# A change to a kernel

A Trainium2 kernel in raw Bass. Each change is traced through the code before it is run; then its result is given, and at the end why.

## The inputs

From the reference program:

~~~python
D_MODEL = 1024
BATCH = 1
SEQ = 256
DEPTH = 2
HEAD_DIM = 64
POOL_WIDTH = D_MODEL // 4
POOL_WINDOWS = (2, 4, 8, 16)
N_POOL_GROUPS = len(POOL_WINDOWS)
POOL_GROUP_DIM = POOL_WIDTH // N_POOL_GROUPS
CONV_WIDTH = (3 * D_MODEL) // 8
CONV_KERNEL = 31
SGU_WIDTH = D_MODEL - POOL_WIDTH - CONV_WIDTH
SGU_HEADS = SGU_WIDTH // HEAD_DIM
CHUNK = 128
D_MIX = POOL_WIDTH + CONV_WIDTH + SGU_WIDTH
D_IN = POOL_WIDTH + 2 * CONV_WIDTH + 2 * SGU_WIDTH
D_FF = ((8 * D_MODEL // 3 + 127) // 128) * 128
N_EXPERTS = 8
TOP_K = 2
D_FF_EXPERT = 7 * D_MODEL // 2
N_MOD = 6
EPS = 1e-6
CTX_LEN = 256
GRID_W = 64
HG_WIDTH = D_MODEL // 2
HG_DIM = 128
HG_HEADS = HG_WIDTH // HG_DIM
CHUNK_2 = 64
DA_WIDTH = D_MODEL // 4
DA_HEADS = 4
DA_V = DA_WIDTH // DA_HEADS
DA_QK = DA_V // 2
DA_QK_WIDTH = DA_HEADS * 2 * DA_QK
Q_BLOCK = 128
ROPE_THETA = 10000.0
ROPE_AXIS_DIM = DA_QK // 2
FT_WIDTH = D_MODEL // 4
FT_GROUPS = 4
MIX_WIDTH = HG_WIDTH + DA_WIDTH + FT_WIDTH
def setup_inputs(seed=0):
    out = dict(first_inputs(seed))
    for name, value in second_inputs(seed + 1).items():
        if name != "x":
            out[name + "_2"] = value
    return out
def setup_inputs(seed=0):
    import zlib
    import numpy as np
    out = dict(_drawn_inputs(seed))
    spreads = {}
    factors = {'conv_b': 5.903,
     'conv_ln_b': 4.011,
     'router_b': 4.011,
     'norm_g_2': 3.037,
     'hg_lb_logits_2': 8.0,
     'hg_onorm_2': 8.0,
     'da_subln_2': 8.0}
    for name, (base, spread) in spreads.items():
        noise = np.random.default_rng([zlib.crc32(name.encode()), seed]).standard_normal(out[name].shape)
        drawn = base * np.exp(spread * noise) if base else spread * noise
        out[name] = __import__('jax').numpy.asarray(drawn.astype(out[name].dtype))
    for name, factor in factors.items():
        out[name] = (out[name] * factor).astype(out[name].dtype)
    return out
~~~

## The kernel

This version passes the check below. Parts that the changes do not touch are left out, as marked.

~~~python
import math
from contextlib import ExitStack
import numpy as np
import concourse.bass as bass
from concourse import mybir
ALU = mybir.AluOpType
ACT = mybir.ActivationFunctionType
F32 = mybir.dt.float32
U8 = mybir.dt.uint8
I32 = mybir.dt.int32
AX_X = mybir.AxisListType.X
P = 128
D = 1024
KC = D // P
# ... lines 15 to 29 left out
SLOTS = 4
HG = 512
HEADS = 4
# ... lines 33 to 41 left out
    def up(self, sem, by=1):
        s = id(sem)
        if self.it is None:
            self.n[s] = self.n.get(s, 0) + by
            return self.n[s]
        assert s in self.per, sem
        self.k[s] = self.k.get(s, 0) + by
        return self.it * self.per[s] + (self.n.get(s, 0) + self.k[s])
# ... lines 50 to 82 left out
def ff_at(kc, g):
    s, i = divmod(kc, 8)
# ... lines 85 to 91 left out
    for lv in range(STRIP_LEVEL, LEVELS):
# ... lines 93 to 130 left out
def program(nc, a, out, stages):
    ctx = ExitStack()
    with ctx:
# ... lines 134 to 137 left out
        ring = [sb(f"weights{j}", [P, KC, 512]) for j in range(SLOTS)]
        x = sb("x", [P, 4, D])
        hT = sb("hT", [P, KC, 512])
# ... lines 141 to 200 left out
        moe_ring = ring + [view(4096 * j, KC, 512) for j in range(3)]
        hT_flat = hT[:, :, :].rearrange("p k t -> p (k t)")
# ... lines 203 to 230 left out
        qT_of = {2: view(8192, HEADS, 4 * P), 3: view(8192, HEADS, TX * P)}
# ... lines 232 to 237 left out
        state = part(mix_flat, 1024, 2, HEADS, P)
# ... lines 239 to 259 left out
        psum = ctx.enter_context(nc.psum_tensor("banks", [P, 8, 512], F32))
# ... lines 261 to 282 left out
        proj = sem("proj_ready")
# ... lines 284 to 348 left out
        def freed_of(L):
            return freed if L < 2 else freed2
# ... lines 351 to 380 left out
        in_copied = sem("in_copied")
# ... lines 382 to 392 left out
        attn_o_sb = sem("attn_o_sb")
        head_ss = sem("head_ss")
        out_normed = sem("out_normed")
        out_turned = sem("out_turned")
        out_copied = sem("out_copied")
        gates_turned = [sem(f"gates_turned{d}") for d in range(2)]
        gates_T = [sem(f"gates_T{d}") for d in range(2)]
        gates_used = [sem(f"gates_used{d}") for d in range(2)]
        level_qk = [sem(f"level_qk{d}") for d in range(2)]
        level_ps = [sem(f"level_ps{d}") for d in range(2)]
        level_put = [sem(f"level_put{d}") for d in range(2)]
        far_scores = [sem(f"far_scores{d}") for d in range(2)]
        kd_turned = [sem(f"kd_turned{d}") for d in range(2)]
        kd_ready = [sem(f"kd_ready{d}") for d in range(2)]
        state_ps = [sem(f"state_ps{d}") for d in range(2)]
        state_done = [sem(f"state_done{d}") for d in range(2)]
        scan_o = [sem(f"scan_o{d}") for d in range(2)]
        o_added = [sem(f"o_added{d}") for d in range(2)]
        SCAN = [(2, 3), (3, 2), (0, 1), (1, 0)]
        LAST = 3
        FIRST = {2: 0, 3: 1, 0: 0, 1: 1}
        MX, NMX, DEN, RDEN, LAM, HS = 24, 26, 28, 30, 32, 36
        def out_bank(L, n, t):
            return (4, 0, 2, 6)[t] + n if L >= 2 and T_OUT[L] == 4 else (4, 6)[t] + n if L >= 2 else ((0, 1), (6, 2))[t][n]
        def down_bank(T, n, t):
            return ((4, 5, 0, 1), (2, 3, 4, 5))[n][t] if T == 4 else 2 + 2 * n + t
        def o_tile(t):
            return f_tok[:, t, FIRST[t], :]
        def o_bank(d):
            return psum[:, d, :]
        def turn_bank(d):
            return psum[:, 2 + d, :]
        def level_bank(d, lv):
            return psum[:, 4 + lv % 2, 256 * d:256 * (d + 1)]
        def gates_before(W):
# ... lines 428 to 433 stand in the diff
            return (n % 2, n // 2) if n < 2 * T_OUT[L] else None
        def start_x(L):
            return sum(2 * T_OUT[m] for m in stages if m < L) + (TX if L >= 2 else 0)
        block = ctx.enter_context(nc.Block())
        ada = [a["ada_w"][l].rearrange("(p k) n -> p k n", k=KC) for l in range(2)] + \
              [a["w_mod_2"][l].rearrange("(p k) n -> p k n", k=KC) for l in range(2)]
        w_in1 = [a["w_in"][l].rearrange("(k p) n -> p k n", p=P) for l in range(2)]
        w_out1 = [a["w_out"][l].rearrange("(k p) n -> p k n", p=P) for l in range(2)]
        w_in2 = [a["w_in_2"][l].rearrange("(k p) n -> p k n", p=P) for l in range(2)]
        w_out2 = [a["w_out_2"][l].rearrange("(k p) n -> p k n", p=P) for l in range(2)]
        ffn_gate = a["ffn_w_gate"][0].rearrange("(k p) n -> p k n", p=P)
        ffn_up = a["ffn_w_up"][0].rearrange("(k p) n -> p k n", p=P)
        ffn_down = a["ffn_w_down"][0].rearrange("(k p) n -> p k n", p=P)
        ffn2_in = [a["w_ffn_in_2"][l].rearrange("(k p) n -> p k n", p=P) for l in range(2)]
        ffn2_down = [a["w_ffn_out_2"][l].rearrange("(k p) n -> p k n", p=P) for l in range(2)]
        moe_gate = a["moe_w_gate"][0].rearrange("e (k p) n -> e p k n", p=P)
        moe_up = a["moe_w_up"][0].rearrange("e (k p) n -> e p k n", p=P)
        moe_down = a["moe_w_down"][0].rearrange("e (k p) n -> e p k n", p=P)
        C1_COLS = [(256, 384), (640, 384), (0, 256), (1408, 384), (1024, 384)]
        C2_COLS = [2560, 3072, 1536, 2048, 512, 0, 1024]
        DOWN = [(n, kb) for n in range(2) for kb in range(3)]
        T_IN = [2, 2, 4, 4]
        T_OUT = [2, 2, 4, 2]
        slot_k1024 = [w.rearrange("p k n -> p (k n)").rearrange("p (k n) -> p k n", n=D)
                      for w in [r[:, :, :] for r in ring] + moe_ring[SLOTS:]]
        slot_k2048 = [r[:, :, :].rearrange("p k n -> p (k n)").rearrange("p (k n) -> p k n", n=2048) for r in ring]
        slot_wide = [w.rearrange("p k n -> p (k n)").rearrange("p (k h n) -> p k h n", h=2, n=D) for w in slot_k1024]
        slot_gu = [w.rearrange("p k (h n) -> p k h n", h=2) for w in slot_k1024]
        @block.sync
        def _(sp):
            c = Count()
            L = 0
            def const_in(dst, src, sem):
                sp.dma_start(dst, src).then_inc(sem, 16)
                loaded[id(sem)] = loaded.get(id(sem), 0) + 16
            def const(dst, src, sem=late_in):
                const_in(dst, src, sem)
            def claim(j, it=0, step=0):
                frd = freed_of(L)[j]
# ... lines 473 to 478 left out
            def plain(src):
# ... lines 480 to 482 left out
                for lo, hi in ((0, h), (h, k)):
                    sp.dma_start(ring[j][:, lo:hi, 0:src.shape[2]], src[:, lo:hi, :]).then_inc(landed_of(L)[j], 16)
                c.up(freed_of(L)[j])
            def mods(loads):
                for M, n in loads:
                    j, (g, r) = next_slot(), divmod(n, 4)
# ... lines 489 to 492 left out
                    c.up(freed_of(L)[j])
            def ffn(gate, up, down):
                with_gu, with_down = mods_of_ffn(L)
                for b in range(11):
# ... lines 497 to 502 left out
                    sp.dma_start(ring[j][:, :, 0:GU], gate[:, :, b * GU:(b + 1) * GU]).then_inc(landed_of(L)[j], 16)
                    sp.dma_start(ring[j][:, :, GU:512], up[:, :, b * GU:(b + 1) * GU]).then_inc(landed_of(L)[j], 16)
                    c.up(freed_of(L)[j])
# ... lines 506 to 509 left out
            def moe(batch):
                def expert(e):
                    for s in range(21):
# ... lines 513 to 516 left out
                        if s < 12:
                            u, quarter = divmod(s, 4)
# ... lines 519 to 522 left out
                        elif s < 14:
                            half = s - 12
                            for h, w in enumerate((moe_gate, moe_up)):
                                sp.dma_start(slot_gu[j][:, :, h, :],
                                             w[bass.ds(e, 1), :, 4 * half:4 * half + 4, 3 * D:FFE])\
# ... lines 528 to 543 left out
                for j in range(7):
                    c.up(freed_of(L)[j], 3 * E_)
# ... lines 546 to 629 left out
        def banks(lo, n=1):
# ... lines 631 to 634 left out
        def _(pe):
            c = Count()
            owed = []
            def tag(ins):
                if owed:
                    ins.then_inc(owed.pop(0), 1)
                return ins
            def pay(bank):
                while owed:
# ... lines 644 to 647 left out
            def take(L):
                g = int(L >= 2)
                j = turns[g] % SLOTS
                turns[g] += 1
                pe.wait_ge(landed_of(L)[j], c.up(landed_of(L)[j], 32))
                return j
            def mods_load(L, r, bank):
                j = take(L)
# ... lines 656 to 666 left out
                owed.append(freed_of(L)[j])
# ... lines 668 to 696 left out
            def project_T(L, chunks, T, place, sem):
                j = take(L)
                for ch in range(chunks):
                    for k in range(KC):
                        mm = pe.matmul(place(ch), ring[j][:, k, ch * P:(ch + 1) * P], hT[:, k, 0:T * P],
# ... lines 702 to 705 left out
                owed.append(freed_of(L)[j])
            def project(L, j, w, tiles, place, sem):
                for t in tiles:
                    for k in range(KC):
                        mm = pe.matmul(place(t), hT[:, k, t * P:(t + 1) * P], ring[j][:, k, 0:w],
# ... lines 711 to 714 left out
                owed.append(freed_of(L)[j])
            def mixer1(L):
                project_T(L, CC, TX, lambda ch: psum[:, ch // 2, (ch % 2) * SEQ:(ch % 2 + 1) * SEQ], proj)
                project_T(L, CC, TX, lambda ch: psum[:, 2 + ch // 2, (ch % 2) * SEQ:(ch % 2 + 1) * SEQ], proj)
                project(L, take(L), POOL_W, range(TX), lambda t: psum[:, 6, t * POOL_W:(t + 1) * POOL_W], pool_in)
                M, groups = mods_of_mixer(L)
                v_slot = take(L)
                mods_load(L, 0, 7)
                project(L, v_slot, SGU_W, range(TX), lambda t: psum[:, 4 + t, 0:SGU_W], proj)
                pe.wait_ge(glu_done, c.up(glu_done))
                project_T(L, CC, TX, lambda ch: psum[:, ch // 2, (ch % 2) * SEQ:(ch % 2 + 1) * SEQ], proj)
# ... lines 726 to 775 left out
            def out_proj1(L):
                w = [take(L), take(L)]
                def rows(t, n, ks):
                    for k in ks:
                        mm = pe.matmul(psum[:, out_bank(L, n, t), :], mixT[:, k, t * P:(t + 1) * P], ring[w[n]][:, k, :],
# ... lines 781 to 805 left out
                owed.append(freed_of(L)[w[0]])
                turn_tile(0, 4)
                rows(1, 1, conv).then_inc(w_out_done, 1)
                owed.append(freed_of(L)[w[1]])
                tile_in()
            def out_proj(L):
                j = [take(L), take(L)]
                for t in range(T_OUT[L]):
                    for n in range(2):
                        for k in range(KC):
                            mm = pe.matmul(psum[:, out_bank(L, n, t), :], mixT[:, k, t * P:(t + 1) * P], ring[j[n]][:, k, :],
# ... lines 817 to 824 left out
                        if t == T_OUT[L] - 1:
                            owed.append(freed_of(L)[j[n]])
                tile_in()
            def mixer2(L):
                W = T_OUT[L]
                units = [(t, h) for t in range(W) for h in range(HEADS)]
                tiles = [0]
                def tile_bank():
                    n = tiles[0]
                    tiles[0] += 1
                    if n >= 2:
                        pe.wait_ge(in_copied, c.up(in_copied))
# ... lines 837 to 870 left out
                def tile(j, t, turned=None):
                    dst = tile_bank()
                    for k in range(KC):
                        mm = pe.matmul(dst, hT[:, k, t * P:(t + 1) * P], ring[j][:, k, :],
# ... lines 875 to 881 left out
                    mm.then_inc(proj, 1)
                def fourier(half, n):
                    dst = tile_bank()
                    s, lo = n // 2, 256 + (n % 2) * P
                    for t in range(TX):
                        if half:
                            mm = pe.matmul(dst[:, 0:SEQ], dft_ch[:, t, :], fu[:, t * SEQ:(t + 1) * SEQ],
                                           start=(t == 0), stop=(t == TX - 1))
                        else:
                            mm = pe.matmul(dst, dvft[:, 2 * s + t, lo:lo + P], dft_tok[:, t, :],
                                           start=(t == 0), stop=(t == TX - 1))
                    mm.then_inc(proj, 1)
                j = [take(L)]
                for n, (b, t) in enumerate(FIRST_TILES[L]):
                    if b == len(j):
                        j.append(take(L))
                    if n in ((1, 3, 4) if L == 2 else (2,)):
                        tile_in()
                    tile(j[b], t, TURNED_IN[L].get(n))
                    if (b, t) == [at for at in FIRST_TILES[L] if at[0] == b][-1]:
                        owed.append(freed_of(L)[j[b]])
                pe.wait_ge(roped, c.up(roped))
                for ch in range(4):
                    for t in range(4):
                        tr = transpose(psum[:, 2 + ch, t * P:(t + 1) * P], dqk[:, t, ch * P:(ch + 1) * P])
                tr.then_inc(dqk_turned, 1)
                for d in range(2):
                    j = take(L)
                    for t in range(4):
                        n = 4 * d + t
                        tile(j, t)
                        attention(n)
                        if fourier_step(L, n):
                            if n == 0:
                                pe.wait_ge(params2_in, PAR2[L])
                            fourier(*fourier_step(L, n))
                    owed.append(freed_of(L)[j])
                j = take(L)
                for t in range(4):
# ... lines 921 to 928 stand in the diff
                                       start=(k == 0), stop=(k == KC - 1))
                        if k < KC - 1:
# ... lines 931 to 937 stand in the diff
                attention(16)
                attention(17)
# ... lines 940 to 945 stand in the diff
                        return
                    first = 2 * (len(of) * n + of.index(lv))
                    for at in (first, first + 1):
                        i, k = divmod(at, KC)
                        if k == 0 and i >= 2:
                            pe.wait_ge(in_copied, c.up(in_copied))
                        t = gates_before(W) + i
                        mm = pe.matmul(gate_bank(i), hT[:, k, t * P:(t + 1) * P], ring[gate_slot][:, k, :],
                                       start=(k == 0), stop=(k == KC - 1))
                        if k == KC - 1:
                            mm.then_inc(proj, 1)
                            if i == within - 1:
                                owed.append(freed_of(L)[gate_slot])
                qT = qT_of[L]
                def turn_gates(n):
                    for d, t in enumerate(SCAN[n]):
                        if n:
                            pe.wait_ge(gates_T[d], c.up(gates_T[d]))
                        if n >= 2:
                            pe.wait_ge(state_done[d], c.up(state_done[d]))
                        for h in range(HEADS):
                            tr = transpose(turn_bank(d)[:, h * P:(h + 1) * P], f_tok[:, t, d, h * P:(h + 1) * P])
                            if h < HEADS - 1:
                                tag(tr)
                        tr.then_inc(gates_turned[d], 1)
                def near(d, dst, k, q):
                    for h in range(HEADS):
                        for b in range(4):
                            at = slice(h * P + STRIP * b, h * P + STRIP * (b + 1))
                            mm = pe.matmul(dst[STRIP * b:STRIP * (b + 1), h * STRIP:(h + 1) * STRIP], k[:, at], q(at),
                                           start=True, stop=True)
                    return mm
                def level(n, d, lv):
                    t = SCAN[n][d]
                    dst, k, q = level_bank(d, lv), k_dec[:, n % 2, d, :], q_dec[:, n % 2, d, :]
                    pe.wait_ge(level_qk[d], c.up(level_qk[d]))
                    if lv == LEVELS - 1:
# ... lines 983 to 985 left out
                        near(d, dst[:, HEADS * STRIP:], k, lambda at: qT[:, at.start // P, t * P + at.start % P:t * P + at.start % P + STRIP])
                    if lv >= STRIP_LEVEL:
                        mm = near(d, dst, k, lambda at: q[:, at])
                    else:
                        m = P >> (lv + 1)
                        for h in range(HEADS):
# ... lines 992 to 997 left out
                def turn_keys(n, d, decayed):
                    pe.wait_ge(gates_T[d], c.at(gates_T[d]) + 1)
                    pe.wait_ge(level_qk[d], decayed)
                    for h in range(HEADS):
                        tr = transpose(turn_bank(d)[:, h * P:(h + 1) * P], k_dec[:, n % 2, d, h * P:(h + 1) * P])
                    tr.then_inc(kd_turned[d], 1)
                def new_state(n, d):
                    t = SCAN[n][d]
                    pe.wait_ge(kd_ready[d], c.up(kd_ready[d]))
                    for h in range(HEADS):
# ... lines 1008 to 1010 left out
                def outputs(n, d):
# ... lines 1012 to 1018 left out
                        pe.wait_ge(o_added[d], c.up(o_added[d]))
                    for h in range(HEADS):
                        at = slice(h * P, (h + 1) * P)
                        if n:
                            tag(pe.matmul(o_bank(d)[:, at], q_dec[:, n % 2, d, at], state[:, d, h, :], start=True, stop=False))
                        mm = pe.matmul(o_bank(d)[:, at], scores[:, n % 2, d, at], v_tok[:, t, at], start=(n == 0), stop=True)
                    mm.then_inc(scan_o[d], 1)
                if L == 3:
                    pe.wait_ge(forget_ready, c.up(forget_ready, 8))
                turn_gates(0)
                pe.wait_ge(attn_o_sb, c.up(attn_o_sb))
                for t in range(W):
                    pe.wait_ge(out_normed, c.up(out_normed))
                    if t >= 2:
                        pe.wait_ge(out_copied, c.up(out_copied))
                    for j in range(2):
                        tr = transpose(psum[:, 6 + t % 2, j * P:(j + 1) * P], od_tok[:, t, j * P:(j + 1) * P])
                    tr.then_inc(out_turned, 1)
                for n, step in enumerate(SCAN):
                    decayed = [c.up(sem) if n else 0 for sem in level_qk]
                    for lv in reversed(range(LEVELS)):
                        for d in range(2):
                            if step[d] < W:
                                level(n, d, lv)
                        for d in range(2):
                            if n and lv == 6:
                                turn_keys(n - 1, d, decayed[d])
                            if n and lv == 5:
                                new_state(n - 1, d)
                            if n and lv == 4 - d:
                                if SCAN[n - 1][d] < W:
                                    outputs(n - 1, d)
                                else:
                                    c.up(level_put[d], LEVELS - 1)
                        if n < LAST and lv == 1:
# ... lines 1054 to 1059 stand in the diff
                    outputs(LAST, d)
                pe.wait_ge(in_copied, c.up(in_copied, 2))
                for s in range(W // 2):
                    spread((6, 2)[s], diag_mix[:, s, :, :])
                for d in range(2):
                    pe.wait_ge(o_added[d], c.up(o_added[d]))
                for t in range(W):
                    pe.wait_ge(out_normed, c.up(out_normed))
                    if t >= 2:
                        pe.wait_ge(out_copied, c.up(out_copied))
                    for h in range(HEADS):
                        tr = transpose(psum[:, 4 + t % 2, h * P:(h + 1) * P], o_tile(t)[:, h * P:(h + 1) * P])
                    tr.then_inc(out_turned, 1)
                pe.wait_ge(out_copied, c.up(out_copied, 2))
                pe.wait_ge(gate_ready, c.up(gate_ready, W // 2))
            def ffn(L, T):
                ffT, _ = ff_space(T)
                with_gu, with_down = mods_of_ffn(L)
                waiting = []
                def ride(loads):
                    for M, n in loads:
                        mods_load(L, n % 4, 6)
                        if n % 4 == 3:
                            waiting.append((M, n // 4))
                def turn_waiting():
                    while waiting:
                        mods_turn(*waiting.pop(0), 7)
                _, hb_tok = cover_space(T)
                hidden = c.at(hb_done)
                js = [take(L) for _ in range(cover_loads(T))]
                for n, (b, t) in enumerate(cover_tiles(T)):
                    if t == T - 1 and b == 0:
                        tile_in()
                    for k in range(KC):
                        mm = pe.matmul(psum[:, n, :], hT[:, k, t * P:(t + 1) * P], ring[js[b]][:, k, :],
                                       start=(k == 0), stop=(k == KC - 1))
# ... lines 1096 to 1100 left out
                    if t == T - 1:
                        owed.append(freed_of(L)[js[b]])
# ... lines 1103 to 1105 left out
                for b in range(len(js), 11):
                    j = take(L)
                    for cc in range(2):
# ... lines 1109 to 1114 left out
                        for half, dst in enumerate(ff_banks(u, T)):
                            lo = half * GU + cc * P
                            for k in range(KC):
                                mm = pe.matmul(dst, ring[j][:, k, lo:lo + P], hT[:, k, 0:T * P],
# ... lines 1119 to 1132 left out
                    owed.append(freed_of(L)[j])
# ... lines 1134 to 1145 left out
                for s, (n, kb) in enumerate(DOWN):
                    j = take(L)
# ... lines 1148 to 1150 left out
                    for t in range(T):
# ... lines 1152 to 1156 left out
                        for k in range(kn):
                            mm = pe.matmul(psum[:, bank, :], ffT[:, 8 * kb + k, t * P:(t + 1) * P], ring[j][:, k, :],
# ... lines 1159 to 1171 left out
                    owed.append(freed_of(L)[j])
# ... lines 1173 to 1180 left out
            def route_logits(t):
                for k in range(KC):
                    mm = pe.matmul(psum[:, 0, t * E_:(t + 1) * E_], hT[:, k, t * P:(t + 1) * P], router[:, k, :],
# ... lines 1184 to 1220 left out
            def moe(batch):
# ... lines 1222 to 1224 left out
                def expert(first=False, last=False):
# ... lines 1226 to 1230 left out
                    def gate_up(r):
# ... lines 1232 to 1234 left out
                        for k in range(KC):
# ... lines 1236 to 1245 left out
                            if g == GROUPS - 1:
                                if k == KC - 1:
                                    owed.append(freed[n % 7])
# ... lines 1249 to 1251 left out
                    def down(s):
# ... lines 1253 to 1268 left out
                        else:
                            mm.then_inc(ex_y_done, 1)
                            owed.append(freed[j])
# ... lines 1272 to 1357 left out
        def _(act):
# ... lines 1359 to 1396 left out
            def norm_copy(L, i, t, bank):
                act.wait_ge(xn_turned, c.up(xn_turned))
                s = t // TX if L >= 2 else 0
                for k in range(KC // 2, KC):
                    ins = act.activation(hT[:, k, t * P:(t + 1) * P], psum[:, bank + 1, (k - 4) * P:(k - 3) * P],
# ... lines 1402 to 1416 left out
            def mixer1(L):
                act.wait_ge(proj, c.up(proj, 2))
# ... lines 1419 to 1425 left out
                act.wait_ge(proj, c.up(proj, 3))
# ... lines 1427 to 1453 left out
                for ch in range(CC):
                    g, b = 96 + 10 + 3 * L + ch, 96 + 16 + 3 * L + ch
                    ins = act.activation(mixT[:, 2 + ch, 0:SEQ], conv_y[:, ch, :], ACT.Silu,
# ... lines 1457 to 1460 left out
            def mixer2(L):
                W = T_OUT[L]
                units = W * HEADS
                def copied(dst, f):
                    act.wait_ge(proj, c.up(proj))
                    act.activation(dst, psum[:, tiles[0] % 2, 0:dst.shape[1]], f).then_inc(in_copied, 1)
                    tiles[0] += 1
                def attention(u):
                    if 0 <= u - 1 < units:
                        act.wait_ge(attn_wT, c.up(attn_wT))
                        n = 4 if (u - 1) // HEADS < TX else 2
                        act.activation(wT[:, (u - 1) % 2, 0:n, :].rearrange("p k q -> p (k q)"),
                                       psum[:, 6, 0:n * P], ACT.Copy).then_inc(attn_wT_sb, 1)
                    if u < units:
                        act.wait_ge(attn_max, c.up(attn_max))
                        N = 512 if u // HEADS < TX else SEQ
                        for m in range(2):
                            ins = act.activation(probs[:, m, 0:N], psum[:, 2 + 2 * (u % 2) + m, 0:N], ACT.Exp,
                                                 bias=st[:, NMX + m:NMX + m + 1], scale=ATT_SCALE,
                                                 accum_out=st[:, DEN + m:DEN + m + 1])
                        ins.then_inc(attn_exp, 1)
                    if 2 <= u < units + 2 and (u - 2) % HEADS == HEADS - 1:
                        act.wait_ge(attn_o, c.up(attn_o, HEADS))
                        act.activation(od_tok[:, (u - 2) // HEADS, :], psum[:, 7, 0:256], ACT.Copy).then_inc(attn_o_sb, 1)
                tiles = [0]
                for n, (b, t) in enumerate(FIRST_TILES[L]):
                    if n in TURNED_IN[L]:
                        norm_copy(L, 0, TURNED_IN[L][n], 6 if L == 3 else 4)
                    copied((dqk, dvft)[b][:, t, :], ACT.Copy)
                act.wait_ge(dqk_turned, c.up(dqk_turned))
                for ch in range(4):
                    ins = act.activation(dqkT[:, ch, :], psum[:, 2 + ch, :], ACT.Copy)
                ins.then_inc(dqkT_ready, 1)
                act.wait_ge(lam_in, c.up(lam_in))
                act.activation(st[:, LAM:LAM + 2], st[:, LAM:LAM + 2], ACT.Exp).then_inc(lam_exp, 1)
                for d in range(2):
                    for t in range(4):
                        n = 4 * d + t
                        copied(f_tok[:, t, d, :], ACT.Sigmoid)
                        attention(n)
                        if fourier_step(L, n):
                            half, f = fourier_step(L, n)
                            copied(mixT[:, 6 + f % 2, (f // 2) * SEQ:(f // 2 + 1) * SEQ] if half else fu, ACT.Copy)
# ... lines 1504 to 1510 stand in the diff
                for t in range(gates_before(W)):
                    copied(g_tok[:, t, :], ACT.Silu)
                attention(17)
                def heads_root(width):
                    act.wait_ge(head_ss, c.up(head_ss))
                    act.activation(st[:, HS:HS + 4 * W], st[:, HS:HS + 4 * W], ACT.Sqrt, bias=eps[:, :], scale=1.0 / width)\
                        .then_inc(root_ready, 1)
                def heads_out(n, lo, bank):
                    for t in range(W):
                        act.wait_ge(out_turned, c.up(out_turned))
                        act.activation(mixT[:, lo:lo + n, t * P:(t + 1) * P],
                                       psum[:, bank + t % 2, 0:n * P].rearrange("p (c t) -> p c t", c=n), ACT.Copy)\
                            .then_inc(out_copied, 1)
                heads_root(64)
                heads = lambda ap: ap.rearrange("p (h n) -> p h n", h=HEADS)
                def gates(n):
                    for d in range(2):
                        act.wait_ge(gates_turned[d], c.up(gates_turned[d]))
                        if n:
                            act.wait_ge(gates_used[d], c.up(gates_used[d]))
                        act.activation(f_T[:, d, :], turn_bank(d), ACT.Copy)
                        act.activation(k_dec[:, n % 2, d, :], turn_bank(d), ACT.Identity, bias=ones[:, 0:1], scale=-1.0)\
                            .then_inc(gates_T[d], 1)
                gates(0)
                heads_out(2, 4, 6)
                for n, step in enumerate(SCAN):
                    if n:
                        for d in range(2):
                            act.wait_ge(kd_turned[d], c.up(kd_turned[d]))
                            act.activation(kd_tok[:, d, :], turn_bank(d), ACT.Copy).then_inc(kd_ready[d], 1)
                    for d in range(2):
                        if step[d] < W:
                            act.wait_ge(level_put[d], c.up(level_put[d], LEVELS - STRIP_LEVEL))
                            for b in range(4):
                                r = slice(STRIP * b, STRIP * (b + 1))
                                ins = act.activation(heads(scores[r, n % 2, d, :])[:, :, r], near_scores[r, n % 2, d, :]
                                                     .rearrange("p (h n) -> p h n", h=HEADS), ACT.Copy)
                            ins.then_inc(far_scores[d], 1)
                            c.up(level_put[d], STRIP_LEVEL)
                        else:
                            c.up(level_put[d], LEVELS - 1)
                    for lv in (1, 0):
                        if n < LAST and lv == 0:
                            gates(n + 1)
                        for d in range(2):
                            if step[d] < W:
                                act.wait_ge(level_ps[d], c.up(level_ps[d], LEVELS - 1 if lv else 1))
                                if d == 0:
                                    act.wait_ge(level_ps[1], c.at(level_ps[1]) + (LEVELS - 1 if lv else 1))
                                m = P >> (lv + 1)
                                for b in range(1 << lv):
                                    key, query = 2 * m * b + m * d, 2 * m * b + m * (1 - d)
                                    ins = act.activation(
                                        heads(scores[key:key + m, n % 2, d, :])[:, :, query:query + m],
# ... lines 1565 to 1570 stand in the diff
                for d in range(2):
                    c.up(gates_used[d])
                for s in range(W // 2):
                    copy_gate(s, (6, 2)[s])
                heads_root(P)
                heads_out(4, 0, 4)
                out_norm(L)
            def ffn(L, T):
                ffT, sg = ff_space(T)
                sg_tok, _ = cover_space(T)
                with_gu, with_down = mods_of_ffn(L)
                for n in range(4):
                    if n == cover_turn(T):
                        norm_copy(L, 1, T - 1, 4)
                    act.wait_ge(gu_done, c.up(gu_done))
                    act.activation(sg_tok[:, n, :], psum[:, n, 0:GU], ACT.Silu).then_inc(silu_done, 1)
                loads = cover_loads(T)
                for b in range(11):
                    if (L, b) == (2, 7):
                        act.wait_ge(bounds_exp_in, 1)
                        act.activation(bounds, bounds, ACT.Exp).then_inc(bounds_exp, 1)
                    for u in (2 * b, 2 * b + 1) if b >= loads else ():
                        act.wait_ge(gu_done, c.up(gu_done))
                        act.activation(sg[:, u % 2, :], ff_banks(u, T)[0], ACT.Silu).then_inc(silu_done, 1)
                    if b == loads:
                        act.wait_ge(cover_turned, c.up(cover_turned))
                        act.activation(arena[:, 0:1024], psum[:, 4:6, :].rearrange("p b n -> p (b n)"), ACT.Copy)\
                            .then_inc(cover_copied, 1)
                    for _, n in with_gu[b]:
                        if n % 4 == 3:
                            copy_rows(6)
                    if 0 <= b - loads < max(T // 2, 1):
                        copy_gate(b - loads, 4)
                for loads in with_down:
                    for _, n in loads:
# ... lines 1606 to 1625 left out
            def moe(batch):
# ... lines 1627 to 1633 left out
                def expert(last=False):
                    for r in range(ROUNDS):
                        act.wait_ge(gu_done_e, c.up(gu_done_e))
                        w = round_of(r)[2]
                        act.activation(ex_sg[:, r % 2, 0:w], psum[:, r % 2, 0:w], ACT.Silu).then_inc(silu_done_e, 1)
# ... lines 1639 to 1656 left out
            act.activation(cond[:, :, 0:3], cond_raw[:, :, :].rearrange("p n k -> p k n"), ACT.Silu).then_inc(cond_ready, 1)
# ... lines 1658 to 1691 left out
        def _(dve):
# ... lines 1693 to 1744 left out
            def norm_copy(L, i, t, bank):
                dve.wait_ge(xn_turned, c.up(xn_turned))
                s = t // TX if L >= 2 else 0
                for k in range(KC // 2):
                    ins = TS(hT[:, k, t * P:(t + 1) * P], psum[:, bank, k * P:(k + 1) * P],
# ... lines 1750 to 1784 left out
            def mixer1(L):
                dve.wait_ge(proj, c.up(proj, 2))
# ... lines 1787 to 1806 left out
                for t in range(TX):
                    dve.wait_ge(proj, c.up(proj))
# ... lines 1809 to 1811 left out
                c.up(proj)
# ... lines 1813 to 1856 left out
            def mixer2(L):
                W = T_OUT[L]
                X = lambda ap: ap.rearrange("p (o n) -> p o n", o=1)
                copied = c.at(in_copied)
                c.up(in_copied, len(FIRST_TILES[L]))
                for t in range(TX):
                    dve.wait_ge(in_copied, copied + FIRST_TILES[L].index((0, t)) + 1)
# ... lines 1864 to 1893 left out
                def attention_max(u):
                    N = 512 if u // HEADS < TX else SEQ
                    dve.wait_ge(attn_scores, c.up(attn_scores))
                    lo = 2 + 2 * (u % 2)
                    link(dve.reduce_max(st[:, MX:MX + 2], psum[:, lo:lo + 2, 0:N], AX_X))
                    TS(st[:, NMX:NMX + 2], st[:, MX:MX + 2], -ATT_SCALE, None, ALU.mult).then_inc(attn_max, 1)
                def attention_weights(u):
                    N = 512 if u // HEADS < TX else SEQ
                    dve.wait_ge(attn_exp, c.up(attn_exp))
                    link(dve.reciprocal(st[:, RDEN:RDEN + 2], st[:, DEN:DEN + 2]))
                    link(TT(st[:, RDEN + 1:RDEN + 2], st[:, RDEN + 1:RDEN + 2], st[:, LAM + 2:LAM + 3], ALU.mult))
                    link(TS(weights[:, u % 2, 0:N], probs[:, 0, 0:N], st[:, RDEN:RDEN + 1], None, ALU.mult))
                    STT(weights[:, u % 2, 0:N], probs[:, 1, 0:N], st[:, RDEN + 1:RDEN + 2], weights[:, u % 2, 0:N],
                        ALU.mult, ALU.add).then_inc(attn_w, 1)
                four = lambda ap: ap.rearrange("p (h n) -> p h n", h=HEADS)
                def head_squares(t, tok, tmp):
                    link(TT(tmp, tok, tok, ALU.mult))
                    ins = dve.reduce_sum(st[:, HS + 4 * t:HS + 4 * t + 4], four(tmp), AX_X)
                    if t == W - 1:
                        ins.then_inc(head_ss, 1)
                    else:
                        link(ins)
                def attention_squares(t):
                    dve.wait_ge(attn_o_sb, c.up(attn_o_sb))
                    head_squares(t, od_tok[:, t, :], od_square)
                units = W * HEADS
                for n in range(16):
                    if n < units:
                        attention_max(n)
                    if n < 8:
                        if L == 3:
                            dve.wait_ge(in_copied, c.at(in_copied) + 1)
                            forget(n // 4, n % 4)
                        c.up(in_copied)
                        if fourier_step(L, n):
                            c.up(in_copied)
                    if n < units:
# ... lines 1931 to 1937 stand in the diff
                    for t in range(W):
                        r = st[:, HS + 4 * t:HS + 4 * t + 4].rearrange("p (h o) -> p h o", o=1).to_broadcast((P, HEADS, width))
                        o = four(tok(t))
                        link(TT(o, o, r, ALU.mult))
                        ins = TT(o, o, X(gain).to_broadcast((P, HEADS, width)), ALU.mult)
                        if times is not None:
                            link(ins)
                            ins = TT(tok(t), tok(t), times[:, t, :], ALU.mult)
                        ins.then_inc(out_normed, 1)
# ... lines 1947 to 1952 stand in the diff
                near = lambda ap: ap.rearrange("p (h n) -> p h n", h=HEADS)
                def products(d, m):
                    if m == 1:
                        return f_T[:, d, :]
# ... lines 1957 to 1962 stand in the diff
                            TT(heads(q_dec[:, n % 2, d, :]), qT[:, :, t * P:(t + 1) * P], heads(f_T[:, d, :]), ALU.mult)\
                                .then_inc(level_qk[d], 1)
                def whole(n, d):
                    lo = HG - 8 + 4 * (n % 2)
                    return block_prod[:, d, lo:lo + HEADS]
                def level(n, d, lv):
                    m = P >> (lv + 1)
                    pairs = HG // (2 * m)
                    want = SCAN[n][d] < W
                    to, of = 1 - d, d
                    if want:
                        dve.wait_ge(level_ps[d], c.up(level_ps[d]))
                    if lv == LEVELS - 2 and not want:
                        dve.wait_ge(gates_used[d], c.at(gates_used[d]))
                    elif lv < LEVELS - 1:
                        dve.wait_ge(level_put[d], c.at(level_put[d]))
                    g = products(d, m).rearrange("p (n two o) -> p n two o", two=2, o=1)
                    blocks = lambda ap: ap.rearrange("p (n two m) -> p n two m", two=2, m=m)
                    if want:
                        q = blocks(q_dec[:, n % 2, d, :])[:, :, to, :]
                        TT(q, q, g[:, :, of, :].to_broadcast((P, pairs, m)), ALU.mult)
                    k = blocks(k_dec[:, n % 2, d, :])[:, :, of, :]
                    ins = TT(k, k, g[:, :, to, :].to_broadcast((P, pairs, m)), ALU.mult)
                    if want or lv == 0:
                        ins.then_inc(level_qk[d], 1)
                    dst = whole(n, d) if lv == 0 else products(d, 2 * m)
                    ins = TT(dst.rearrange("p (n o) -> p n o", o=1), g[:, :, 0, :], g[:, :, 1, :], ALU.mult)
                    if lv == LEVELS - 1:
                        ins.then_inc(gates_used[d], 1)
                    if want and lv >= STRIP_LEVEL:
                        s = near(near_scores[:, n % 2, d, :])
                        ps = level_bank(d, lv)
                        if lv == LEVELS - 1:
                            diag = eye[:, :].rearrange("p (o n) -> p o n", o=1).to_broadcast((P, HEADS, STRIP))
                            if d == 0:
                                dve.wait_ge(level_ps[1], c.at(level_ps[1]) + 1)
# ... lines 1999 to 2001 left out
                        mask = X(masks[:, d, lv - STRIP_LEVEL, :]).to_broadcast((P, HEADS, STRIP))
# ... lines 2003 to 2009 left out
                def update_state(n, d):
                    dve.wait_ge(state_ps[d], c.up(state_ps[d]))
                    for h in range(HEADS):
# ... lines 2013 to 2046 left out
                dve.wait_ge(in_copied, c.at(in_copied))
# ... lines 2048 to 2053 left out
            def ffn(L, T):
# ... lines 2055 to 2078 left out
                for u in range(2 * cover_loads(T), FFC):
                    if L == 2 and u in (12, 16, 18):
                        lower_bounds((12, 16, 18).index(u))
# ... lines 2082 to 2296 left out
~~~

## The check

Each version is built for the chip and then run in the instruction-level simulator with its race detector on. The run must end, and the outputs must be finite and agree with the reference within bounds. A version can fail by a data race, a semaphore race, a deadlock, NaN or inf, wrong values, a read of memory that it has not written, or a refusal by the build. The simulator fills memory that was never written with NaN and refuses most reads of bytes that still belong to an earlier tile.

## Change 1, to the kernel above

~~~diff
--- before.py
+++ after.py
@@ -428,6 +428,8 @@
             return 1 if W == 4 else 0
         def gate_bank(i):
             return psum[:, 6 + i % 2, :]
+        def query_bank(h):
+            return psum[:, 4 + h // 2, 256 * (h % 2):256 * (h % 2 + 1)]
         def gates_within(n, W):
             return (n + 1) * (W - gates_before(W)) // 4
         def fourier_step(L, n):
@@ -921,8 +923,8 @@
                     tile(j, t)
                     attention(8 + t)
                 owed.append(freed_of(L)[j])
-                j = take(L)
-                for h in range(HEADS):
+                query_slot = j = take(L)
+                for h in range(HEADS) if W == 4 else ():
                     dst = tile_bank()[:, 0:W * P]
                     for k in range(KC):
                         mm = pe.matmul(dst, ring[j][:, k, h * P:(h + 1) * P], hT[:, k, 0:W * P],
@@ -931,7 +933,8 @@
                             tag(mm)
                     mm.then_inc(proj, 1)
                     attention(12 + h)
-                owed.append(freed_of(L)[j])
+                if W == 4:
+                    owed.append(freed_of(L)[j])
                 gate_slot = take(L)
                 for t in range(gates_before(W)):
                     tile(gate_slot, t)
@@ -940,6 +943,18 @@
                 pe.wait_ge(in_copied, c.up(in_copied, 2))
                 pay(0)
                 within = W - gates_before(W)
+                def query_part(n, lv):
+                    if W == 4 or n > 1 or lv not in (5, 4, 3, 1):
+                        return
+                    h, half = divmod(4 * n + (5, 4, 3, 1).index(lv), 2)
+                    for k in range(4 * half, 4 * half + 4):
+                        mm = pe.matmul(query_bank(h), ring[query_slot][:, k, h * P:(h + 1) * P], hT[:, k, 0:W * P],
+                                       start=(k == 0), stop=(k == KC - 1))
+                    if half and h % 2:
+                        mm.then_inc(proj, 1)
+                        c.up(in_copied)
+                    if (h, half) == (HEADS - 1, 1):
+                        owed.append(freed_of(L)[query_slot])
                 def gate_part(n, lv):
                     of = (2, 1, 0) if within == 3 else (2, 0)
                     if lv not in of:
@@ -1054,6 +1069,7 @@
                             turn_gates(n + 1)
                         if n == 0 and lv == 2:
                             pe.wait_ge(out_copied, c.up(out_copied, 2))
+                        query_part(n, lv)
                         gate_part(n, lv)
                 for d in range(2):
                     c.up(gates_T[d])
@@ -1504,7 +1520,7 @@
                 for t in range(4):
                     copied(v_tok[:, t, :], ACT.Copy)
                     attention(8 + t)
-                for h in range(HEADS):
+                for h in range(HEADS) if W == 4 else ():
                     copied(qT_of[L][:, h, :], ACT.Silu)
                     attention(12 + h)
                 attention(16)
@@ -1565,6 +1581,10 @@
                                         level_bank(d, lv)[key:key + m, 0:HEADS * m].rearrange("p (h n) -> p h n", h=HEADS),
                                         ACT.Copy)
                                 ins.then_inc(far_scores[d], 1)
+                    if W == 2 and n < 2:
+                        act.wait_ge(proj, c.up(proj))
+                        act.activation(qT_of[L][:, 2 * n:2 * n + 2, :].rearrange("p h t -> p (h t)"), psum[:, 4 + n, :], ACT.Silu)                            .then_inc(in_copied, 1)
+                        c.up(in_copied)
                     for i in range(gates_within(n - 1, W), gates_within(n, W)):
                         act.wait_ge(proj, c.up(proj))
                         act.activation(g_tok[:, gates_before(W) + i, :], gate_bank(i), ACT.Silu).then_inc(in_copied, 1)
@@ -1931,7 +1951,7 @@
                         attention_weights(n)
                     if n % HEADS == HEADS - 1 and 1 <= n // HEADS < W:
                         attention_squares(n // HEADS - 1)
-                c.up(in_copied, 8)
+                c.up(in_copied, 8 if W == 4 else 4)
                 def head_norm(tok, width, gain, times):
                     dve.wait_ge(root_ready, c.up(root_ready))
                     link(dve.reciprocal(st[:, HS:HS + 4 * W], st[:, HS:HS + 4 * W]))
@@ -1947,6 +1967,7 @@
                 attention_squares(W - 1)
                 head_norm(lambda t: od_tok[:, t, :], 64, subln, None)
                 dve.wait_ge(in_copied, c.at(in_copied))
+                queries_in = c.up(in_copied, 2) if W == 2 else 0
                 c.up(in_copied, W)
                 qT = qT_of[L]
                 heads = lambda ap: ap.rearrange("p (h n) -> p h n", h=HEADS)
@@ -1957,6 +1978,8 @@
                     lo = HG - 2 * HG // m
                     return block_prod[:, d, lo:lo + HG // m]
                 def start_pair(n):
+                    if W == 2 and n == 2:
+                        dve.wait_ge(in_copied, queries_in)
                     for d, t in enumerate(SCAN[n]):
                         dve.wait_ge(gates_T[d], c.up(gates_T[d]))
                         if t < W:
~~~

### Trace

1. Hunks in order.
 - `query_bank(h)`: PSUM bank 4 + h//2, column half h%2.
 - PE: for W == 2 the query loop and its `attention(12 + h)` calls vanish; the slot is kept as `query_slot` and not owed at once.
 - PE: `query_part(n, lv)` does half a head (4 k steps) per call, with proj increments and an `in_copied` count.
 - PE: the call sits before `gate_part`.
 - ACT: the query copies and `attention(12 + h)` vanish for W == 2.
 - ACT: in scan steps 0 and 1, one Silu of a whole bank into two heads of `qT`, incrementing `in_copied`.
 - DVE: the skip of `in_copied` goes from 8 to 4; `queries_in` is base + 2; `start_pair(2)` waits for it.

2. Scope. `T_OUT = [2, 2, 4, 2]`, so only L = 3 has W = 2. For L = 2 each conditional takes the old branch: `query_part` returns on `W == 4`, DVE still counts 8, `queries_in` is 0 and unused.

3. Trips of `query_part`. Here lv runs 6 to 0.
 - n = 0: lv 5, 4, 3, 1 give (h, half) = (0,0), (0,1), (1,0), (1,1).
 - n = 1: the same levels give (2,0), (2,1), (3,0), (3,1).
 - k runs 0..3, then 4..7, so each head gets all eight k.
 - proj rises at n=0 lv=1 (bank 4 full) and n=1 lv=1 (bank 5 full).

4. Does splitting an accumulation, with two heads in one bank, lose sums? `start=(k == 0)` of head 1 clears the written-bits of bank 4. The Trainium skill's PSUM page says such a clear drops bits, not data, and hurts only a group still open. Head 0 has finished k = 7 before head 1 starts, so nothing adds to it later. Between the halves, `gate_part` writes bank 6 or 7 and turns write banks 2 and 3: other zero regions. The sums hold.

5. Are banks 4 and 5 free at n=0 lv=5? The last earlier users are the attention scores of odd units, `2 + 2 * (u % 2) + m`, u = 7. DVE takes the maximum and ACT the Exp before the weights and output of that unit. PE waits `attn_o_sb` before the scan loop, which follows the outputs of all heads; that in turn follows Exp of u = 7. The out-norm transposes use banks 6 and 7. `level` writes 4 and 5 only where `step[d] < W`; steps 0 and 1 have t = 2, 3, so it is not called. `new_state`'s lines are left out; `turn_gates` waiting on `state_done` for n >= 2 fits banks 2 and 3.

6. Does ACT's read of bank 4 meet a PE write? PE goes on to bank 5 at n=1 while ACT may still read bank 4: different banks. PE next writes bank 4 in `level(2, d, 6)` and bank 5 in `level(2, d, 5)`. Both wait `level_qk[d]`; the first such count for step 2 comes from DVE's `start_pair(2)`, issued after `dve.wait_ge(in_copied, queries_in)`, which needs both ACT reads complete. The chain ACT to DVE to PE orders it.

7. `in_copied` counts. Let N be ACT's tile copies without queries.
 - PE: each tile past the first two adds 1, then `c.up(in_copied, 2)` waits N.
 - PE: `query_part` adds 2. In `gate_part` i is 0 or 1, so no wait is counted; the final `c.up(in_copied, 2)` waits N + 4.
 - ACT produces N + 1 + 1 + 2 = N + 4.
 - DVE: the skip of 4 covers `v_tok`, its wait is N, `queries_in` is N + 2, then W = 2 more gives N + 4 for `g_tok`.
 The only incrementer is ACT, in the order query, query, gate, gate if step 8 holds. ACT's extra `c.up(in_copied)` matters only if ACT waits on it; no printed ACT line does.

8. proj order. `gates_before(2)` is 0 and within is 2. `gate_part` covers `at` 0..3 at n=0, 4..7 at n=1, so gate 0 is complete at n=1 lv=0, and gate 1 at n=3 lv=0. PE's order is query 0 (n=0 lv=1), query 1 (n=1 lv=1), gate 0, gate 1. ACT: n=0 takes a query and `range(0, 0)`; n=1 takes a query then gate 0 (`range(0, 1)`); n=3 gate 1. They match one for one.

9. Can the new waits form a cycle? ACT at n=1 does `kd_turned`, then `gates(2)`, then proj. PE at n=1 lv=1 does `turn_gates(2)` and then `query_part`, which has no waits. `start_pair(2)` already needed `gates_T` from `gates(2)`; the new demand adds only that PE pass from `turn_gates(2)` to the matmuls behind it, and that ACT pass to its next instruction. At n=0 the same holds with `gates(1)`. DVE's loop order (lines 2013 to 2046) is left out, but wherever `start_pair(2)` sits it already depended on this point. No cycle.

10. Readers of `qT`. `start_pair` multiplies by it only where t < W, first at n = 2, behind the new wait. PE's `near` at lv = 6 reads it behind `level_qk`, so behind that wait too. The output `[:, 2n:2n+2, :]` is 2 × 256 = 512 contiguous columns, equal to `psum[:, 4 + n, :]`; ACT may read PSUM and write SBUF.

11. Do operands survive? `hT[:, k, 0:256]` must live until n=1 lv=1. Gate 0 reads columns 0..127 until n=1 lv=0 and gate 1 columns 128..255 until n=3, so both halves are kept anyway. The ring slot is owed only after head 3 and paid by a later `tag`, such as in `turn_gates(3)`. Until then the two slots after `gate_slot` remain for the output weights. SP's next claim of the query slot merely waits longer.

12. Dropped `attention` calls. With 8 units, ACT acts for u up to 9, and calls 8..11 remain. PE's body is left out, but its outputs feed ACT's waits at u = 9 and calls 10 and 11 remain. The removed `tag` for the v slot is replaced by `pay(0)`, after `in_copied` has reached N, so bank 0 is free. ACT's later `gates(0)` waits `gates_turned`, which PE signals after all attention work.

13. Weighing. Counts, banks and ordering agree on all three engines. The riskiest access is PE's `level` at step 2 over banks 4 and 5, still to be read by ACT; `dve.wait_ge(in_copied, queries_in)` closes it through `level_qk`. The forecast is that the version passes; what remains open lies in omitted lines.

Verdict before the run: it passes the check (chance of passing: 87 in 100).

### Result

The version passed the check. It also gave the right result on a Trainium2 chip.

## Why change 1 passed

A near version failed with a data race:

~~~text
PsumBankConflict: PSUM bank conflict (core 0): Activation READ(banks) and the earlier PE WRITE(banks) both use PSUM bank 4, partitions 0-31, and nothing orders them: the earlier instruction is PE instruction #8346 and engine Activation is only synchronized with PE instructions through #8342.
Prior Instruction I-12002 :  PE Matmult out=[dt.float32@banks_set+2304:[[4096, 128], [1, 256]]] in=[dt.float32@sb_hT_set+3584:[[4096, 128], [1, 256]], dt.float32@sb_weights3_set+3712:[[4096, 128], [1, 128]]] start_tensor_calc=False stop_tensor_calc=True tile_size=(128, 128) tile_position=(0, 0)  update:S[proj_ready]++1
[cut]
~~~

From that version to this one:

~~~diff
--- before.py
+++ after.py
@@ -951,5 +951,5 @@
                         mm = pe.matmul(query_bank(h), ring[query_slot][:, k, h * P:(h + 1) * P], hT[:, k, 0:W * P],
                                        start=(k == 0), stop=(k == KC - 1))
-                    if half:
+                    if half and h % 2:
                         mm.then_inc(proj, 1)
                         c.up(in_copied)
@@ -1582,7 +1582,7 @@
                                         ACT.Copy)
                                 ins.then_inc(far_scores[d], 1)
-                    for h in (2 * n, 2 * n + 1) if W == 2 and n < 2 else ():
+                    if W == 2 and n < 2:
                         act.wait_ge(proj, c.up(proj))
-                        act.activation(qT_of[L][:, h, :], query_bank(h), ACT.Silu).then_inc(in_copied, 1)
+                        act.activation(qT_of[L][:, 2 * n:2 * n + 2, :].rearrange("p h t -> p (h t)"), psum[:, 4 + n, :], ACT.Silu)                            .then_inc(in_copied, 1)
                         c.up(in_copied)
                     for i in range(gates_within(n - 1, W), gates_within(n, W)):
@@ -1968,5 +1968,5 @@
                 head_norm(lambda t: od_tok[:, t, :], 64, subln, None)
                 dve.wait_ge(in_copied, c.at(in_copied))
-                queries_in = c.up(in_copied, 4) if W == 2 else 0
+                queries_in = c.up(in_copied, 2) if W == 2 else 0
                 c.up(in_copied, W)
                 qT = qT_of[L]
~~~

The tightest place is one PSUM bank shared by two query heads: PE fills head 2n, then head 2n + 1, in bank 4 + n, and ACT reads that bank. In this version `if half and h % 2:` puts the proj increment only on the odd head's k = 7 matmul, so the one `act.wait_ge(proj, c.up(proj))` passes when both halves are written, and one Silu reads `psum[:, 4 + n, :]`.

The near version incremented at `if half:` and read `query_bank(h)` one head at a time. Its message names a PE write at element 2304 = 4·512 + 256, so bank 4, second half: head 1. The moving operand starts at 3584 = 7·512, so k = 7. The ACT read is not printed; by the code it is head 0's Silu, since head 1's waits for the very matmul named. ACT's `gates(1)` has already waited for `turn_gates(1)`, which fits #8342, so head 1's k = 0..3 are ordered before that read; nothing orders it after k = 4..7. Different columns do not help: the Trainium skill's PSUM page says two engines collide per bank and quadrant, disjoint columns included, with an error and wrong reads. That rule decides the case, and the message agrees.

The counts follow: two ACT increments, hence `c.up(in_copied, 2)`. On the far side, PE's next writes to banks 4 and 5, in `level` at n = 2, wait on `level_qk`, which DVE raises after waiting `queries_in`.

The trace in hindsight. The forecast was right. Steps 3 and 6 decided it: proj rises only with "bank 4 full", and PE then goes on to bank 5. Recounted: eight query calls; two proj increments; gates finishing at n=1 lv=0 and n=3 lv=0; N + 4 in total on `in_copied`. Step 3's levels 6 to 0 fit `lv == 6` and `P >> (lv + 1)`, though the line setting `LEVELS` is not printed. Step 5 guessed `new_state`'s banks; step 9 leaned on DVE's omitted loop, step 12 on PE's omitted attention body. The pass settles these doubts for the checker; the correct chip run agrees with them.

To carry over. When a projection is split into parts that share a PSUM bank and are read by another engine, check that the reader's semaphore rises only after the last write to that whole bank, not after the columns being read, unless the later writes to that bank wait for the read.
